# A change to a kernel

A Trainium2 kernel in raw Bass. Each change is traced through the code before it is run; then its result is given, and at the end why.

## The inputs

From the reference program:

~~~python
D_MODEL = 1024
BATCH = 1
SEQ = 256
DEPTH = 1
D_MIX = D_MODEL
D_CONV = D_MIX // 2
D_RET = D_MIX - D_CONV
N_RET_HEADS = 4
RET_HEAD_DIM = D_RET // N_RET_HEADS
CONV_WIDTH = 31
CHUNK = 128
D_FF = ((8 * D_MODEL // 3 + 255) // 256) * 256
D_PLE = 256
ROPE_BASE = 10000.0
EPS = 1e-6
D_IN = 2 * D_CONV + 4 * D_RET
DEPTH_2 = 2
GRID_W = 64
CTX_LEN = 256
N_MIXERS = 2
HEAD_DIM = 64
DA_HEADS = D_MODEL // (2 * HEAD_DIM)
NA_HEADS = D_MODEL // HEAD_DIM
NA_WIN_ROWS = 8
NA_WIN_COLS = 16
D_FF_2 = ((8 * D_MODEL + 3 * 256 - 1) // (3 * 256)) * 256
ROPE_THETA = 10000.0
Q_BLOCK = 128
_drawn_inputs = setup_inputs
def setup_inputs(seed=0):
    out = dict(first_inputs(seed))
    for name, value in second_inputs(seed + 1).items():
        if name != "x":
            out[name + "_2"] = value
    return out
def setup_inputs(seed=0):
    import zlib
    import numpy as np
    out = dict(_drawn_inputs(seed))
    spreads = {}
    factors = {'mix_pre_norm': 4.377,
     'conv_dw_b': 4.599,
     'conv_ln_w': 8.0,
     'conv_ln_b': 8.0,
     'mix_post_norm': 7.416,
     'ffn_pre_norm': 7.502,
     'ffn_post_norm': 8.0,
     'ple_post_norm': 8.0,
     'ada_b_2': 4.408,
     'norm_mix_2': 8.0,
     'norm_ffn_2': 5.067,
     'da_lambda_q1_2': 7.526,
     'da_lambda_k1_2': 8.0,
     'da_subln_2': 8.0,
     'na_rpb_2': 200.0,
     'norm_final_2': 23.274}
    for name, (base, spread) in spreads.items():
        noise = np.random.default_rng([zlib.crc32(name.encode()), seed]).standard_normal(out[name].shape)
        drawn = base * np.exp(spread * noise) if base else spread * noise
        out[name] = __import__('jax').numpy.asarray(drawn.astype(out[name].dtype))
    for name, factor in factors.items():
        out[name] = (out[name] * factor).astype(out[name].dtype)
    return out
~~~

## The kernel

This version passes the check below. Parts that the changes do not touch are left out, as marked.

~~~python
from contextlib import ExitStack
import numpy as np
import concourse.bass as bass
from concourse import mybir
F32 = mybir.dt.float32
F32R = mybir.dt.float32r
BF16 = mybir.dt.bfloat16
ALU = mybir.AluOpType
ACT = mybir.ActivationFunctionType
AX_X = mybir.AxisListType.X
P = 128
D = 1024
KT = D // P
SEQ = 256
NT = 2 * SEQ
FF = 2816
FT = FF // P
EPS = 1e-6
HALF = 4
SLOTS = 4
CONV_W = 31
CONV_T = 4
# ... lines 23 to 37 left out
def plan():
    out, step, pair = {}, 0, 0
# ... lines 40 to 44 left out
PH, STEPS = plan()
UNITS = 2 * STEPS
Q0, QP0 = 2 * PH["q0"].step0, PH["q0"].pair0
CHUNKS, CHUNK = 4, 6
# ... lines 49 to 55 left out
XL_COUNT = {"m0": 6 * KT, "f0": 8 * KT, "m1": 10 * KT, "f1": 11 * KT}
# ... lines 57 to 68 left out
ADA_SLOTS = 4
# ... lines 70 to 80 left out
def last_tenant(name, s):
    last = None
    for other, (_, slots, a0, units) in ADA_WOVEN.items():
        if other == name:
            return last
        if s < slots:
            last = max(a for a in range(a0, a0 + units) if (a - a0) % slots == s)
# ... lines 88 to 93 left out
def build(nc, wall, wada, cond, xin, pin, par, tab, tab_ret, tab_rope, tab_mask, rpb, out):
    with ExitStack() as ctx:
        sems = {}
        def S(name):
            if name not in sems:
                sems[name] = ctx.enter_context(nc.semaphore(name))
            return sems[name]
# ... lines 101 to 106 left out
        def at(name, shape, offset, dt=F32):
            size = 4 * int(np.prod(shape[1:]))
            assert offset + size <= base + arena_bytes, (name, offset + size - base - arena_bytes)
            return nc.alloc_sbuf_tensor_at(name, shape, dt, offset=offset)
        def sb(name, shape, dt=F32):
            o = cursor[0]
            cursor[0] = (o + 4 * int(np.prod(shape[1:])) + 31) // 32 * 32
            return at(name, shape, o, dt)
        class Region:
            def __init__(self, offset, size):
                self.o, self.end = offset, offset + size
            def take(self, name, shape, dt=F32):
                o = self.o
                self.o = (o + 4 * int(np.prod(shape[1:])) + 31) // 32 * 32
                assert self.o <= self.end, (name, self.o - self.end)
# ... lines 122 to 129 stand in the diff
        wh = sb("wh", [P, SLOTS, HALF, 256], F32R)
        wl = sb("wl", [P, SLOTS, HALF, 256], F32R)
        rstd = sb("rstd", [P, NT])
        ones = sb("ones", [P, P])
        ident = sb("ident", [P, P])
        mod = sb("mod", [P, 2, 48, 2])
        gsc = sb("gsc", [P, 2, 2, KT, 2])
        lam4 = sb("lam4", [P, 8])
        eps = sb("eps", [P, 1])
        idle = sb("idle", [P, 1])
        big_at = cursor[0]
        BIG = 4 * FT * NT * 2
        assert big_at + BIG <= base + arena_bytes, big_at + BIG - base - arena_bytes
        prm_at = (big_at + BIG + 31) // 32 * 32
        prm = at("prm", [P, NPAR], prm_at)
        sq = at("sq", [P, KT, NT], xs_at)
        fh = {SEQ: at("fh1", [P, FT, SEQ], big_at, F32R), NT: at("fh2", [P, FT, NT], big_at, F32R)}
        fl = {SEQ: at("fl1", [P, FT, SEQ], big_at + 4 * FT * SEQ, F32R),
# ... lines 148 to 153 stand in the diff
        up = r.take("up", [P, CONV_T, CONV_W - 1 + SEQ])
        cy = r.take("cy", [P, CONV_T, SEQ])
        sw = r.take("sw", [P, 8, SEQ])
        st = r.take("st", [P, RET_H, 384])
        on = r.take("on", [P, 2, RET_H, P])
# ... lines 159 to 161 left out
        csb = at("csb", [P, 2, D], big_at + BIG - 8 * D)
        ada = at("ada", [P, ADA_SLOTS, D], big_at + BIG - 8 * D - 4 * D * ADA_SLOTS)
        ada_late = at("ada_late", [P, 2, D], y_at + 8 * D)
        spare = (prm_at + 4 * PAT["lam"][0] + 31) // 32 * 32
        unread = nc.alloc_sbuf_tensor_at("unread", [P, D], BF16, offset=spare)
        assert r.o <= big_at + BIG - 8 * D - 4 * D * ADA_SLOTS and spare + 2 * D <= base + arena_bytes
        mix = at("mix", [P, KT, SEQ], y_at)
# ... lines 169 to 174 left out
        qk = r.take("qk", [P, 2, KT, NT])
        vv = r.take("vv", [P, 4, D])
        rope = r.take("rope", [P, 2, SEQ])
        qkr = r.take("qkr", [P, 2, 2, NT])
# ... lines 179 to 185 left out
        sww = at("sww", [P, 2, KT, SEQ], y_at)
        r = Region(big_at, BIG)
        q1 = r.take("q1", [P, KT, SEQ])
        k1 = r.take("k1", [P, KT, NT])
# ... lines 190 to 197 left out
        ps = ctx.enter_context(nc.psum_tensor("ps", [P, 8, 512], F32))
# ... lines 199 to 202 left out
        ada_used = S("ada_used")
        bank_free = S("bank_free")
        def pair_banks(j, n, wide=False):
# ... lines 206 to 210 left out
        def tile_bank(j, o, n, wide=False):
            return ps[:, j, o * SEQ:o * SEQ + SEQ] if n == SEQ and not wide else ps[:, 2 * j + o, 0:n]
# ... lines 213 to 221 left out
        def run(eng, ph, body, peel=0):
# ... lines 223 to 229 left out
        def pair_done(eng, ph, i, pair):
            eng.wait_ge(units_done, i * (2 * ph.body) + (2 * ph.step0 + 2 * ph.per_pair * (pair + 1) + SLOTS))
# ... lines 232 to 268 left out
        def _(sp):
            def load(u_, slot, at_=None):
                sp.wait_ge(lo_ready, u_ + 1)
                sp.dma_start(raw[:, slot, :, :], wall[u_ if at_ is None else at_, :, :, :]).then_inc(landed[slot], 16)
            def swap_halves(j):
                sp.wait_ge(bank_free, QP0 + 3 * j + 2 + 2)
# ... lines 275 to 423 left out
        def _(act):
            def high(u_, n, slot):
                act.wait_ge(landed[slot], n * 16)
                act.wait_ge(units_done, u_ + 1)
                nc.scalar.activation(wh[:, slot, :, :], raw[:, slot, :, :], ACT.Copy).then_inc(hi_ready, 1)
# ... lines 429 to 456 left out
            def split(sem, count0, src, n, scale=None):
                for k in range(KT):
                    act.wait_ge(S(sem), count0 + k + 1)
                    nc.scalar.activation(xh[:, k, 0:n], src[:, k, 0:n], ACT.Copy,
                                         scale=1.0 if scale is None else scale[:, k:k + 1]).then_inc(S("xh_ready"), 1)
# ... lines 462 to 473 left out
            nc.scalar.activation(csb[:], csb[:], ACT.Silu).then_inc(S("cond_ready"), 1)
# ... lines 475 to 485 left out
            def take(ph, i, j, dst, src, func):
                pair_done(act, ph, i, j)
                act.wait_ge(bank_free, i * 2 + (ph.pair0 + j + 2))
                settled(act)
                nc.scalar.activation(dst, src, func).then_inc(bank_free, 1)
# ... lines 491 to 497 left out
            def take_qkg(i):
                gate = isinstance(i, int)
                if gate:
                    act.wait_ge(bank_free, PH["in_f"].pair0 + 4 + 2)
# ... lines 502 to 504 left out
                for j in range(2):
                    high_step(PH["in_f"], i, j)
                    take(PH["in_f"], i, j, u[:, bass.ds(i * 4 + (2 * j + 4), 2), :], pair_banks(j, SEQ),
                         ACT.Silu if gate else ACT.Copy)
            run(act, PH["in_f"], take_qkg, peel=1)
            for j in range(2):
                high_step(PH["in_v"], 0, j)
                take(PH["in_v"], 0, j, vb[:, :, 256 * j:256 * j + 256],
                     ps[:, 2 * j:2 * j + 1, :].rearrange("p a (b c) -> p (a b) c", b=2), ACT.Copy)
# ... lines 514 to 526 left out
            preload(ACT.Silu)
            act.wait_ge(S("ln_scaled"), 1)
            for c in range(CONV_T):
                nc.scalar.activation(mix[:, c, :], cy[:, c, :], ACT.Silu, scale=par_ap("ln_w", c, 1),
                                     bias=par_ap("ln_b", c, 1)).then_inc(S("mix_conv"), 1)
                act.wait_ge(S("mix_conv"), c + 1)
                nc.scalar.activation(xh[:, c, 0:SEQ], mix[:, c, :], ACT.Copy).then_inc(S("xh_ready"), 1)
            act.wait_ge(S("mix_ret"), 1)
            for c in range(CONV_T, KT):
                nc.scalar.activation(xh[:, c, 0:SEQ], mix[:, c, :], ACT.Copy).then_inc(S("xh_ready"), 1)
            act.wait_ge(S("ret_on"), 1)
            act.wait_ge(S("ln_root"), 1)
            condition_to(csb_ps)
            stream_only(PH["out"])
# ... lines 541 to 553 stand in the diff
                preload(ACT.Silu)
                run(act, ph, body)
            gate_up(PH["gu"], SEQ, 0)
            stream_only(PH["dn"])
            act.wait_ge(bank_free, PH["pp"].pair0 + 2)
            act.dma_start(ptf[:], pin).then_inc(S("p_in"), 16)
            root("fpost1", SEQ)
            act.wait_ge(S("ctx_in"), 16)
            norm("c0", h, NT, t0=SEQ)
            act.wait_ge(S("p_in"), 16)
            nc.scalar.activation(pth[:], ptf[:], ACT.Copy).then_inc(S("p_hi"), 1)
            high_step(PH["pp"], 0, 0)
            split("h_ready", KT, h, SEQ)
            def gate_e(i):
                ph = PH["pg"]
                for j in range(2):
                    high_step(ph, i, j)
                    pair_done(act, ph, i, j)
                    act.wait_ge(bank_free, i * 2 + (ph.pair0 + j + 1))
                    nc.scalar.activation(sil[:, j, :].rearrange("p (a b) -> p a b", a=2),
# ... lines 574 to 578 left out
            for l in range(2):
                if l == 0:
                    norm("m0", h, SEQ, 2 * KT)
                else:
                    root("m1", NT)
                split_shifted((2 + 2 * l) * KT, l, 0, NT)
# ... lines 585 to 592 left out
                if l == 0:
# ... lines 594 to 639 left out
                    act.wait_ge(S("osq_done"), 2 + 4 * DA_H)
                    nc.scalar.activation(ort[:], ort[:], ACT.Sqrt, scale=1.0 / P, bias=eps[:, 0:1]).then_inc(S("da_root"), 1)
                    for t in range(4):
                        for b in range(2):
                            act.wait_ge(S("o_t"), 2 * t + b + 1)
                            nc.scalar.activation(xh[:, 4 * b:4 * b + 4, t * P:t * P + P],
                                                 ps[:, b + 2 * (t % 2), :].rearrange("p (a b) -> p a b", a=4), ACT.Copy,
                                                 scale=par_ap("subln")).then_inc(S("oh_ready"), 1)
                else:
                    def nprobs(v):
                        for m in range(2):
                            act.wait_ge(S("npt_psum"), v * 2 + (m + 5))
                            act.wait_ge(S("npv_done"), v + 2)
                            nc.scalar.activation(pt1[:, m, :, :], ps[:, 4 + m, :].rearrange("p (a b) -> p a b", a=4), ACT.Copy)\
                                .then_inc(S("npt_ready"), 1)
                    act.wait_ge(bank_free, PH["wo1"].pair0 + 2)
# ... lines 656 to 666 left out
                    for t in range(2):
                        for b in range(2):
                            act.wait_ge(S("no_t"), 2 * t + b + 1)
                            nc.scalar.activation(xh[:, 4 * b:4 * b + 4, t * P:t * P + P].rearrange("p a (r c) -> p a r c", c=64),
                                                 ps[:, b + 2 * t, :].rearrange("p (a r c) -> p a r c", a=4, c=64)[:, :, :, ::-1],
                                                 ACT.Copy)\
                                .then_inc(S("oh_ready"), 1)
                n = NT if l == 0 else SEQ
                stream_only(PH[f"wo{l}"])
                root(f"f{l}", n)
# ... lines 677 to 683 stand in the diff
        def _(pe):
            def unit_ready(ph, i, j, half):
                c = 2 * (ph.step0 + j) + half
                pe.wait_ge(lo_ready, i * (2 * ph.body) + (c + 1 + SLOTS))
                return c % SLOTS
            def banks_ready(ph, i, pair):
                pe.wait_ge(bank_free, i * 2 + (ph.pair0 + pair + 1))
            def three(o, wa, wb, xa, xb, start, stop):
# ... lines 692 to 698 stand in the diff
                        if j % ph.per_pair == 0:
                            banks_ready(ph, i, pair)
                        for half in range(2):
                            slot = unit_ready(ph, i, j, half)
                            k0 = 2 * HALF * (j % ph.per_pair) + HALF * half
                            for o in range(2):
                                c = slice(o * P, o * P + P)
                                for kk in range(min(HALF, ktiles - k0)):
                                    k = k0 + kk
# ... lines 708 to 713 stand in the diff
                run(pe, ph, body)
            def tokens(ph, tiles):
                def body(i):
                    for j in range(2):
                        banks_ready(ph, i, j)
                        for half in range(2):
                            slot = unit_ready(ph, i, j, half)
                            for t in range(tiles):
                                o = ps[:, 2 * j + t // 2, (t % 2) * 256:(t % 2) * 256 + 256]
                                for kk in range(HALF):
                                    k = HALF * half + kk
                                    xa, xb = xh[:, k, t * P:t * P + P], xl[:, k, t * P:t * P + P]
                                    s0, s1_ = k == 0 and t % 2 == 0, k == KT - 1
                                    nc.tensor.matmul(o, xa, wh[:, slot, kk, :], start=s0, stop=False, skip_group_check=True)
                                    nc.tensor.matmul(o, xb, wh[:, slot, kk, :], start=False, stop=False, skip_group_check=True)
                                    mm = nc.tensor.matmul(o, xa, wl[:, slot, kk, :], start=False, stop=s1_,
                                                          skip_group_check=True)
                            mm.then_inc(units_done, 1)
                run(pe, ph, body)
            def norm_sum(name, n, t0=0):
# ... lines 734 to 736 left out
                if name in SUMMED:
                    pe.wait_ge(S("acc_ready"), 9 * list(SUMMED).index(name) + 9)
                    mm = nc.tensor.matmul(ps[:, 4, 0:n], ones[:], square_sums(name, n)[1], start=True, stop=True)
                else:
                    tiles = sum(KT for other in NORMS[:m] if other not in SUMMED)
                    for k in range(KT):
                        pe.wait_ge(S("sq_ready"), tiles + k + 1)
                        mm = nc.tensor.matmul(ps[:, 4, t0:n], ones[:], sq[:, k, t0:n], start=k == 0, stop=k == KT - 1)
                mm.then_inc(S("sum_ready"), 1)
# ... lines 746 to 751 left out
            features(PH["in_u"], SEQ, fresh=("xl_ready", 0, 1))
            features(PH["in_f"], SEQ)
# ... lines 754 to 756 left out
            pe.wait_ge(bank_free, PH["out"].pair0 + 2)
# ... lines 758 to 767 left out
            for c in range(CONV_T):
                mm = nc.tensor.matmul(ps[:, 4, 0:SEQ], ones[:], cy[:, c, :], start=c == 0, stop=c == CONV_T - 1)
            mm.then_inc(S("ln_sum"), 1)
            for hd in range(RET_H):
# ... lines 772 to 775 left out
                mm = nc.tensor.matmul(ps[:, 3, c], st[:, hd, 256:384], vb[:, 1, c], start=False, stop=True)
            mm.then_inc(S("ret_o"), 1)
            pe.wait_ge(S("dev_sq"), 1)
            for c in range(CONV_T):
                mm = nc.tensor.matmul(ps[:, 5, 0:SEQ], ones[:], sq[:, c, 0:SEQ], start=c == 0, stop=c == CONV_T - 1)
            mm.then_inc(S("ln_sum"), 1)
            pe.wait_ge(S("ret_on"), 1)
            for hd in range(RET_H):
                for t in range(2):
                    mm = nc.tensor.transpose(ps[:, hd // 2, (hd % 2) * 256 + t * P:(hd % 2) * 256 + t * P + P],
                                             on[:, t, hd, :], ident[:])
            mm.then_inc(S("ret_t"), 1)
# ... lines 788 to 798 left out
            for pair in range(4):
                pe.wait_ge(bank_free, ph.pair0 + pair + 1)
                for o in range(2 * pair, 2 * pair + 2):
                    for k in range(2):
                        mm = three(tile_bank(pair % 2, o % 2, SEQ), flat[k][0][:, o * P:o * P + P],
                                   flat[k][1][:, o * P:o * P + P], pth[:, k, :], ptl[:, k, :], k == 0 and o % 2 == 0, k == 1)
                if pair < 3:
                    mm.then_inc(S("pp_ready"), 1)
            mm.then_inc(units_done, 2)
            features(PH["pg"], SEQ, fresh=("xl_ready", 3 * KT, 1))
            norm_sum("ple1", SEQ)
            for l in range(2):
                n = NT if l == 0 else SEQ
                norm_sum(f"m{l}", NT if l else SEQ)
                if l == 1:
# ... lines 814 to 816 left out
                    pe.wait_ge(bank_free, PH["wo1"].pair0 + 2)
                if l == 0:
                    def project(n, part):
                        pair, m, half = n // 2, n % CHUNK // 2, n % 2
                        slot, b = (Q0 + n) % SLOTS, 2 * (pair % 2)
                        if part == 0:
                            if half == 0:
                                pe.wait_ge(bank_free, QP0 + pair + 1)
                            pe.wait_ge(lo_ready, Q0 + n + 1 + SLOTS)
                        if m < 2:
                            c = slice(part * P, part * P + P)
                            for kk in range(HALF):
                                k = HALF * half + kk
                                if part == 0 and pair == 0:
                                    pe.wait_ge(S("xl_ready"), XL_COUNT["m0"] - 2 * KT + 2 * (k + 1))
                                mm = three(ps[:, b + part, :], wh[:, slot, kk, c], wl[:, slot, kk, c], xh[:, k, :], xl[:, k, :],
                                           k == 0, k == KT - 1)
                        else:
                            for t in range(2 * part, 2 * part + 2):
                                o = ps[:, b + part, (t % 2) * 256:(t % 2) * 256 + 256]
                                for kk in range(HALF):
                                    k = HALF * half + kk
                                    xa, xb = xh[:, k, t * P:t * P + P], xl[:, k, t * P:t * P + P]
                                    nc.tensor.matmul(o, xa, wh[:, slot, kk, :], start=k == 0 and t % 2 == 0, stop=False,
                                                     skip_group_check=True)
                                    nc.tensor.matmul(o, xb, wh[:, slot, kk, :], start=False, stop=False, skip_group_check=True)
                                    mm = nc.tensor.matmul(o, xa, wl[:, slot, kk, :], start=False, stop=k == KT - 1,
                                                          skip_group_check=True)
                        if part == 1:
                            mm.then_inc(units_done, 1)
                    def reuse(w, sem, each):
                        if w == WOVEN + 1:
                            pe.wait_ge(bank_free, PH["wo0"].pair0 + 2)
                        elif w:
                            pe.wait_ge(S(sem), each * (w if w <= WOVEN else w - 1))
                    def scores(w):
# ... lines 853 to 856 left out
                        for m in range(2):
                            rows = slice(64 * m, 64 * m + 64)
                            if k3 < 2:
                                mm = nc.tensor.matmul(ps[:, b + m, :], qkr[rows, hh, 0, k3 * P:k3 * P + P],
                                                      qkr[rows, hh, 1, :], start=True, stop=True)
                            else:
                                for t in range(2):
                                    mm = nc.tensor.matmul(ps[:, b + m, t * 256:t * 256 + 256],
                                                          qkr[rows, hh, 0, SEQ + t * P:SEQ + t * P + P],
                                                          qkr[rows, hh, 1, SEQ:NT], start=True, stop=True)
                        mm.then_inc(S("s_ready"), 1)
                    def turn(w):
# ... lines 869 to 871 left out
                        for t in range(4):
                            mm = nc.tensor.transpose(ps[:, b, t * P:t * P + P], e2[:, q, 0, t * P:t * P + P], ident[:])
                        mm.then_inc(S("pt_psum"), 1)
                    def values(w):
                        q, head, k3, b = w % 2, w // 3, w % 3, 7 - 4 * set_of(w)
                        reuse(w, "o_taken", 1)
                        pe.wait_ge(bank_free, QP0 + 3 * (head // 2) + 3 + 2)
                        pe.wait_ge(S("pt_ready"), w + 1)
                        for t in range(1 if k3 < 2 else 2):
                            for c in range(4 if k3 < 2 else 2):
                                mm = nc.tensor.matmul(ps[:, b, t * P:t * P + P], pt[:, q, 2 * t + c, :],
                                                      vv[:, c if k3 < 2 else 2 + c, head * P:head * P + P], start=c == 0,
                                                      stop=c == (3 if k3 < 2 else 1))
                        mm.then_inc(S("pv_done"), 1)
# ... lines 886 to 904 left out
                    for t in range(4):
                        pe.wait_ge(S("da_scaled"), t + 1)
                        for b in range(2):
                            if t >= 2:
                                pe.wait_ge(S("ol_ready"), 2 * (t - 2) + b + 1)
                            for hd in range(4):
                                mm = nc.tensor.transpose(ps[:, b + 2 * (t % 2), hd * P:hd * P + P],
                                                         qk[:, 0, 4 * b + hd, t * P:t * P + P], ident[:])
                            mm.then_inc(S("o_t"), 1)
                    pe.wait_ge(S("ol_ready"), 8)
                else:
                    def nturn(v, q):
                        for m in range(2):
                            pe.wait_ge(S("ne_ready"), v * 2 + (m + 5))
                            pe.wait_ge(S("npt_ready"), v * 2 + (m + 1))
                            for c in range(4):
                                mm = nc.tensor.transpose(ps[:, 4 + m, c * P:c * P + P], e1[:, q, m, c * P:c * P + P], ident[:])
                            mm.then_inc(S("npt_psum"), 1)
                    def nvalues(v, tile, q):
                        pe.wait_ge(S("no_taken"), v + 1)
                        for m in range(2):
                            pe.wait_ge(S("npt_ready"), v * 2 + (m + 3))
                            for c in range(4):
                                mm = nc.tensor.matmul(ps[:, 6 + q, 64 * m:64 * m + 64], pt1[:, m, c, :],
                                                      v1[:, c, bass.ds(tile * P + 64 * m, 64)],
                                                      start=m == 0 and c == 0, stop=c == 3, skip_group_check=True)
                        mm.then_inc(S("npv_done"), 1)
                    def step(i, w):
                        if live(i, w, KT // 2, 4):
# ... lines 934 to 937 left out
                            for m in range(2):
                                rows = slice(64 * m, 64 * m + 64)
                                mm = nc.tensor.matmul(ps[:, 2 * q + m, :], qks[rows, b, t * P:t * P + P], qks[rows, b, SEQ:],
                                                      start=True, stop=True)
                            mm.then_inc(S("ns_ready"), 1)
# ... lines 943 to 947 left out
                    pe.wait_ge(S("no_taken"), 2 + NA_H)
                    for t in range(2):
                        for b in range(2):
                            for hd in range(4):
                                c = (4 * b + hd) * P
                                mm = nc.tensor.transpose(ps[:, b + 2 * t, hd * P:hd * P + P], o1[:, t, c:c + P], ident[:])
                            mm.then_inc(S("no_t"), 1)
# ... lines 955 to 968 stand in the diff
            for m in range(2):
                V.tensor_tensor(y[:, m, 0:64], par_ap("lam", 128 * m, 64), par_ap("lam", 128 * m + 64, 64), ALU.mult)\
                    .then_inc(S("lam_mul"), 1)
            dve.wait_ge(S("lam_mul"), 2)
            V.tensor_reduce(lam4[:, 0:2], y[:, 0:2, 0:64], AX_X, ALU.add).then_inc(S("lam_dot"), 1)
# ... lines 974 to 983 left out
            def scale_in(src, n, gain):
                def scaled(k):
                    V.tensor_tensor(y[:, k, 0:n], src[:, k, 0:n], rstd[:, 0:n], ALU.mult).then_inc(S("xr_ready"), 1)
                def low(k):
                    xh_count[0] += 1
                    dve.wait_ge(S("xh_ready"), xh_count[0])
                    V.scalar_tensor_tensor(xl[:, k, 0:n], y[:, k, 0:n], gain[:, k:k + 1], xh[:, k, 0:n].bitcast(F32),
                                           ALU.mult, ALU.subtract).then_inc(S("xl_ready"), 1)
                lagged(scaled, low, 2)
            def modulate(l, w, n):
# ... lines 994 to 999 left out
                def low(k):
                    for c, t in enumerate(parts):
                        xh_count[0] += 1
                        dve.wait_ge(S("xh_ready"), xh_count[0])
                        V.scalar_tensor_tensor(xl[:, k, t], y[:, k, t], mod[:, l, section(l, 3 * w) + k, c:c + 1],
                                               xh[:, k, t].bitcast(F32), ALU.add, ALU.subtract).then_inc(S("xl_ready"), 1)
                lagged(scaled, low, 2)
            mod_flat = mod[:].rearrange("p l t c -> p (l t) c")
            def condition(ph, i, j):
# ... lines 1009 to 1014 left out
                for s in range(per * j, per * j + per):
# ... lines 1016 to 1018 left out
                    dve.wait_ge(ada_used, i * (2 * per) + (a0 + s + ADA_SLOTS))
# ... lines 1020 to 1026 left out
                    ins.then_inc(ada_used, 1)
            def modulation(l, parts):
                last_row = l * ADA_UNITS + max(section(l, part) for part in parts) + KT
                dve.wait_ge(ada_used, last_row + ADA_SLOTS)
# ... lines 1031 to 1036 left out
                for w, name in enumerate(("n_mix", "n_ffn")):
                    if 1 + 3 * w in parts:
                        o = section(l, 1 + 3 * w)
                        V.scalar_tensor_tensor(gsc[:, l, w, :, :], mod[:, l, o:o + KT, :], 1.0,
                                               par_ap(name, l * KT, KT).unsqueeze(2).to_broadcast([P, KT, 2]),
                                               ALU.add, ALU.mult).then_inc(S("gsc_ready"), 1)
                dve.wait_ge(S("gsc_ready"), 2 * (l + 1))
            def low_of(src, n):
                for k in range(KT):
                    xh_count[0] += 1
                    dve.wait_ge(S("xh_ready"), xh_count[0])
                    V.tensor_tensor(xl[:, k, 0:n], src[:, k, 0:n], xh[:, k, 0:n].bitcast(F32), ALU.subtract)\
                        .then_inc(S("xl_ready"), 1)
            def add_normed(src, gain):
# ... lines 1051 to 1053 left out
                def add(k):
                    post[0] += 1
                    dve.wait_ge(S("post_scaled"), post[0])
                    V.tensor_tensor(h[:, k, 0:SEQ], h[:, k, 0:SEQ], src[:, k, 0:SEQ], ALU.add).then_inc(S("h_ready"), 1)
# ... lines 1058 to 1061 left out
            def add_squares(name, n, ph, i, j, src):
# ... lines 1063 to 1066 left out
                dve.wait_ge(bank_free, i * 2 + (ph.pair0 + j + 3))
# ... lines 1068 to 1070 left out
                V.tensor_tensor(acc, acc, new[:, 0, :], ALU.add).then_inc(S("acc_ready"), 1)
                dve.wait_ge(S("acc_ready"), i * 4 + (9 * m + 2 * j + 2))
                V.tensor_tensor(acc, acc, new[:, 1, :], ALU.add).then_inc(S("acc_ready"), 1)
            post = [0]
            def take(ph, n, dst, falling=False, norm=None, scale=1.0, wide=False):
                def body(i):
                    for j in range(2):
                        condition(ph, i, j)
                        pair_done(dve, ph, i, j)
                        src, to = pair_banks(j, n, wide), dst[:, bass.ds(i * 4 + 2 * j, 2), 0:n]
# ... lines 1081 to 1083 left out
                        V.tensor_scalar(to, src, scale, None, ALU.mult).then_inc(bank_free, 1)
# ... lines 1085 to 1087 left out
            def take_tokens(ph, tiles, dst):
                def body(i):
                    for j in range(2):
                        condition(ph, i, j)
                        pair_done(dve, ph, i, j)
                        V.tensor_scalar(dst[:, :, bass.ds(i * 512 + 256 * j, 256)],
                                        ps[:, 2 * j:2 * j + tiles // 2, :].rearrange("p a (b c) -> p (a b) c", b=2),
                                        1.0, None, ALU.mult).then_inc(bank_free, 1)
                run(dve, ph, body)
            def take_gated(ph, n, l, w, norm):
                def body(i):
                    for j in range(2):
                        condition(ph, i, j)
                        pair_done(dve, ph, i, j)
                        for o in range(2):
                            for c in range(n // SEQ):
                                t = slice(c * SEQ, c * SEQ + SEQ)
                                k = i * 4 + (2 * j + o)
                                g = mod[:, l, bass.ds(i * 4 + (2 * j + o + section(l, 2 + 3 * w)), 1), c:c + 1].rearrange("p a b -> p (a b)")
                                hk = h[:, bass.ds(k, 1), t].rearrange("p a b -> p (a b)")
                                ins = V.scalar_tensor_tensor(hk, tile_bank(j, o, n)[:, t], g, hk, ALU.mult, ALU.add)
                        ins.then_inc(bank_free, 1)
# ... lines 1110 to 1122 stand in the diff
                                        fh[n][:, f1, :].rearrange("p a b -> p (a b)").bitcast(F32),
                                        ALU.subtract).then_inc(S("f_lo"), 1)
                run(dve, ph, body)
            recip("pre1", SEQ)
            scale_in(h, SEQ, par_ap("mix_pre"))
            ph = PH["in_u"]
            for j in range(2):
                condition(ph, 0, j)
            for j in range(2):
                pair_done(dve, ph, 1, j)
                dve.wait_ge(bank_free, ph.pair0 + 4 + j)
                V.tensor_tensor(up[:, 2 * j:2 * j + 2, CONV_W - 1:], pair_banks(j, SEQ), u[:, 2 * j:2 * j + 2, :],
                                ALU.mult).then_inc(bank_free, 1)
            dve.wait_ge(bank_free, ph.pair0 + 4 + 2)
            for c in range(CONV_T):
                V.tensor_scalar(conv_ps[:, c, :], up[:, c, 0:SEQ], par_ap("conv_w", c * CONV_W, 1), par_ap("conv_b", c, 1),
                                ALU.mult, ALU.add).then_inc(S("conv_tap"), 1)
            cw0 = PAT["conv_w"][0]
            with dve.Fori(1, CONV_W - 1) as i:
                for c in range(CONV_T):
                    dve.wait_ge(S("conv_tap"), i * CONV_T + (c - CONV_T + 1))
                    V.scalar_tensor_tensor(conv_ps[:, c, :], up[:, c, bass.ds(i, SEQ)], prm[:, bass.ds(i + (cw0 + c * CONV_W), 1)],
                                           conv_ps[:, c, :], ALU.mult, ALU.add).then_inc(S("conv_tap"), 1)
            last = CONV_W - 1
            for c in range(CONV_T):
                dve.wait_ge(S("conv_tap"), last * CONV_T + (c - CONV_T + 1))
                V.scalar_tensor_tensor(cy[:, c, :], up[:, c, last:last + SEQ], par_ap("conv_w", c * CONV_W + last, 1),
                                       conv_ps[:, c, :], ALU.mult, ALU.add).then_inc(S("conv_tap"), 1)
# ... lines 1151 to 1155 left out
            V.tensor_tensor(u[:, 10:12, :], u[:, 10:12, :], sw[:, 6:8, :], ALU.add).then_inc(S("ret_k_roped"), 1)
# ... lines 1157 to 1160 left out
            for c in range(CONV_T):
                ins = V.scalar_tensor_tensor(cy[:, c, :], ps[:, 4, 0:SEQ], -1.0 / 512, cy[:, c, :], ALU.mult, ALU.add)
            ins.then_inc(S("dev_ready"), 1)
            dve.wait_ge(S("ret_sq"), 1)
            V.tensor_reduce(ssq[:], on[:].rearrange("p a b c -> p (a b) c"), AX_X, ALU.add).then_inc(S("ret_ssq"), 1)
# ... lines 1166 to 1196 left out
            for pair in range(4):
                if pair < 3:
                    dve.wait_ge(S("pp_ready"), pair + 1)
                else:
                    dve.wait_ge(units_done, 2 * ph.step0 + 2 + SLOTS)
                V.tensor_copy(ppo[:, 2 * pair:2 * pair + 2, :], pair_banks(pair % 2, SEQ)).then_inc(bank_free, 1)
            def gated_e(i):
                ph = PH["pg"]
                for j in range(2):
# ... lines 1206 to 1208 left out
                    V.tensor_tensor(pp2, pp2, sil[:, j, :].rearrange("p (a b) -> p a b", a=2), ALU.mult).then_inc(bank_free, 1)
# ... lines 1210 to 1215 left out
            for l in range(2):
# ... lines 1217 to 1221 left out
                if l == 0:
                    def take_pair(pair):
                        j, m, b = pair // 3, pair % 3, 2 * (pair % 2)
                        dve.wait_ge(units_done, Q0 + 2 * pair + 2 + SLOTS)
                        src = ps[:, b:b + 2, :]
                        if m < 2:
                            V.tensor_scalar(qk[:, m, 2 * j:2 * j + 2, :], src, 1.0, None, ALU.mult).then_inc(bank_free, 1)
                        else:
                            V.tensor_scalar(vv[:, :, 256 * j:256 * j + 256], src.rearrange("p a (b c) -> p (a b) c", b=2),
                                            1.0, None, ALU.mult).then_inc(bank_free, 1)
# ... lines 1232 to 1257 left out
                    def squares(w):
                        head, k3 = w // 3, w % 3
                        dve.wait_ge(S("o_taken"), w + 1)
                        for t in range(1 if k3 < 2 else 2):
                            dve.wait_ge(S("osq_done"), head * 4 + (k3 + t + 1))
                            o_ = qk[:, 0, head, (k3 + t) * P:(k3 + t) * P + P]
                            V.scalar_tensor_tensor(osq[:, (k3 + t) % 2, :], o_, 1.0, o_, ALU.mult, ALU.mult,
                                                   accum_out=ort[:, k3 + t, head:head + 1]).then_inc(S("osq_done"), 1)
# ... lines 1266 to 1293 left out
                    for t in range(4):
                        for b in range(2):
                            dve.wait_ge(S("oh_ready"), 2 * t + b + 1)
                            x_ = (slice(None), slice(4 * b, 4 * b + 4), slice(t * P, t * P + P))
                            V.scalar_tensor_tensor(xl[x_], ps[:, b + 2 * (t % 2), :].rearrange("p (a b) -> p a b", a=4),
                                                   par_ap("subln"), xh[x_].bitcast(F32), ALU.mult, ALU.subtract)\
                                .then_inc(S("ol_ready"), 1)
                else:
                    take(PH["q1"], SEQ, q1, falling=True, scale=0.125, wide=True)
                    take(PH["k1"], NT, k1)
                    dve.wait_ge(S("bias_in"), 16 * 16)
                    dve.wait_ge(S("mask_in"), 16)
                    for t in range(2):
                        V.tensor_tensor(bias[:, t, :, :], bias[:, t, :, :], mask[:].unsqueeze(1).to_broadcast([P, NA_H, SEQ]),
                                        ALU.add).then_inc(S("masked"), 1)
                    take_tokens(PH["v1"], 4, v1)
                    dve.wait_ge(S("masked"), 2)
                    def nmax(i, w):
# ... lines 1312 to 1314 left out
                        pair = ps[:, 2 * q:2 * q + 2, :]
                        link(V.tensor_tensor(pair[:, :, 0:SEQ], pair[:, :, 0:SEQ], bias[:, t, heads, :], ALU.add))
                        link(V.tensor_reduce(sm1[:, r4, 0:2], pair, AX_X, ALU.max))
                        V.tensor_scalar(sm1[:, r4, 2:4], sm1[:, r4, 0:2], -1.0, None, ALU.mult).then_inc(S("ns_max"), 1)
                    def ntake(i, w):
# ... lines 1320 to 1322 left out
                        V.tensor_tensor(o1[:, t, bass.ds(i * 256 + (w // 2) * P, P)].rearrange("p (m c) -> p m c", m=2),
                                        ps[:, 6 + q, 0:P].rearrange("p (m c) -> p m c", m=2),
                                        sm1[:, r4, 6:8].unsqueeze(2).to_broadcast([P, 2, 64]), ALU.mult).then_inc(S("no_taken"), 1)
# ... lines 1326 to 1331 left out
                    for t in range(2):
                        for b in range(2):
                            dve.wait_ge(S("oh_ready"), 8 + 2 * t + b + 1)
                            x_ = (slice(None), slice(4 * b, 4 * b + 4), slice(t * P, t * P + P))
                            V.tensor_tensor(xl[x_].rearrange("p a (r c) -> p a r c", c=64),
                                            ps[:, b + 2 * t, :].rearrange("p (a r c) -> p a r c", a=4, c=64)[:, :, :, ::-1],
                                            xh[x_].bitcast(F32).rearrange("p a (r c) -> p a r c", c=64), ALU.subtract).then_inc(S("nol_ready"), 1)
# ... lines 1339 to 1345 stand in the diff
            recip("final", SEQ)
            for k in range(KT):
                V.scalar_tensor_tensor(y[:, k, 0:SEQ], h[:, k, 0:SEQ], par_ap("final", k, 1), rstd[:, 0:SEQ], ALU.mult, ALU.mult)\
                    .then_inc(S("final_ready"), 1)
def tiles_of(w):
    k, n = w.shape
# ... lines 1352 to 1355 left out
def gate_up_tiles(g, u):
    both = np.stack([g.reshape(D, FT, P), u.reshape(D, FT, P)], axis=2)
# ... lines 1358 to 1393 left out
def kernel(**inputs):
# ... lines 1395 to 1403 left out
    for l in range(2):
# ... lines 1405 to 1409 left out
        gu = g["ffn_w_gate_up_2"][l]
# ... lines 1411 to 1439 left out
~~~

## The check

Each version is built for the chip and then run in the instruction-level simulator with its race detector on. The run must end, and the outputs must be finite and agree with the reference within bounds. A version can fail by a data race, a semaphore race, a deadlock, NaN or inf, wrong values, a read of memory that it has not written, or a refusal by the build. The simulator fills memory that was never written with NaN and refuses most reads of bytes that still belong to an earlier tile.

## Change 1, to the kernel above

~~~diff
--- before.py
+++ after.py
@@ -122,8 +122,8 @@
                 return at(name, shape, o, dt)
         h = sb("h", [P, KT, NT])
         xs_at = cursor[0]
-        xh = sb("xh", [P, KT, NT], F32R)
-        xl = sb("xl", [P, KT, NT], F32R)
+        xhl = sb("xhl", [P, 2, KT, NT], F32R)
+        xh, xl = xhl[:, 0, :, :], xhl[:, 1, :, :]
         y = sb("y", [P, KT, NT])
         y_at = cursor[0] - 4 * KT * NT
         raw = sb("raw", [P, SLOTS, HALF, 256])
@@ -148,6 +148,7 @@
               NT: at("fl2", [P, FT, NT], big_at + 4 * FT * NT, F32R)}
         sil = at("sil", [P, 2, NT], y_at)
         ft = at("ft", [P, 2, NT], y_at + 8 * NT)
+        half_b = at("half_b", [P, 2, SEQ], y_at + 16 * NT)
         r = Region(big_at, BIG)
         u = r.take("u", [P, 16, SEQ])
         vb = r.take("vb", [P, 2, 512])
@@ -541,13 +542,17 @@
             root("post1", SEQ)
             norm("fpre1", h, SEQ, 0)
             split("xr_ready", KT, y, SEQ, par_ap("ffn_pre"))
-            def gate_up(ph, n, f0):
+            def gate_up(ph, n, f0, join=False):
                 def body(i):
                     for j in range(2):
                         high_step(ph, i, j)
                         pair_done(act, ph, i, j)
+                        if join:
+                            act.wait_ge(S("halves_added"), i * 2 + (j + 1))
+                            nc.scalar.activation(half_b[:], ps[:, 2 * j:2 * j + 2, SEQ:NT], ACT.Copy).then_inc(S("half_copied"), 1)
+                            act.wait_ge(S("halves_added"), i * 2 + (j + 2))
                         act.wait_ge(S("f_lo"), i * 2 + (f0 + j + 1))
-                        nc.scalar.activation(sil[:, j, 0:n], tile_bank(j, 0, n), ACT.Silu).then_inc(S("silu_ready"), 1)
+                        nc.scalar.activation(sil[:, j, 0:n], tile_bank(j, 0, n, join), ACT.Silu).then_inc(S("silu_ready"), 1)
                         act.wait_ge(bank_free, i * 2 + (ph.pair0 + j + 3))
                         settled(act)
                         nc.scalar.activation(fh[n][:, i * 2 + j, :], ft[:, j, 0:n], ACT.Copy).then_inc(S("f_hi"), 1)
@@ -677,7 +682,7 @@
                 split_shifted((3 + 2 * l) * KT, l, 3, n)
                 if l == 0:
                     condition_to(csb_late)
-                gate_up(PH[f"gu{l}"], n, FT * (l + 1))
+                gate_up(PH[f"gu{l}"], n, FT * (l + 1), l == 1)
                 stream_only(PH[f"dn{l}"], peel=l)
             root("final", SEQ)
         @block.tensor
@@ -692,7 +697,10 @@
                 nc.tensor.matmul(o, wa, xa, start=start, stop=False, skip_group_check=True)
                 nc.tensor.matmul(o, wa, xb, start=False, stop=False, skip_group_check=True)
                 return nc.tensor.matmul(o, wb, xa, start=False, stop=stop, skip_group_check=True)
-            def features(ph, n, a=xh, b=xl, ktiles=KT, fresh=None, wide=False):
+            def joined(o, wa, wb, x, k, last):
+                nc.tensor.matmul(o, wa, x[:, :, k, 0:SEQ], start=k == 0, stop=False, skip_group_check=True)
+                return nc.tensor.matmul(o[:, 0:SEQ], wb, x[:, 0, k, 0:SEQ], start=False, stop=k == last, skip_group_check=True)
+            def features(ph, n, a=xh, b=xl, ktiles=KT, fresh=None, wide=False, join=None):
                 def body(i):
                     for j in range(ph.body):
                         pair = j // ph.per_pair
@@ -708,6 +716,9 @@
                                     if fresh and o == 0 and pair == 0:
                                         sem, n0, each = fresh
                                         pe.wait_ge(S(sem), n0 + each * (k + 1))
+                                    if join is not None:
+                                        mm = joined(ps[:, 2 * pair + o, :], wh[:, slot, kk, c], wl[:, slot, kk, c], join, k, ktiles - 1)
+                                        continue
                                     mm = three(tile_bank(pair, o, n, wide), wh[:, slot, kk, c], wl[:, slot, kk, c],
                                                a[:, k, 0:n], b[:, k, 0:n], k == 0 and (n == NT or wide or o == 0), k == ktiles - 1)
                             mm.then_inc(units_done, 1)
@@ -955,14 +966,15 @@
                     pe.wait_ge(S("nol_ready"), 4)
                 features(PH[f"wo{l}"], n)
                 norm_sum(f"f{l}", n)
-                features(PH[f"gu{l}"], n, fresh=("xl_ready", XL_COUNT[f"f{l}"] - n // SEQ * KT, n // SEQ))
+                features(PH[f"gu{l}"], n, fresh=("xl_ready", XL_COUNT[f"f{l}"] - n // SEQ * KT, n // SEQ),
+                         join=xhl if l else None)
                 features(PH[f"dn{l}"], n, fh[n], fl[n], FT, fresh=("f_lo", 2 + FT * (l + 1), 1))
             norm_sum("final", SEQ)
         @block.vector
         def _(dve):
             link = Link(dve, "dve_link")
             V = nc.vector
-            for name, n in (("ada_used", ADA_SLOTS), ("bank_free", 2), ("f_lo", 2), ("osq_done", 2), ("npt_ready", 2), ("no_taken", 2)):
+            for name, n in (("ada_used", ADA_SLOTS), ("bank_free", 2), ("f_lo", 2), ("osq_done", 2), ("npt_ready", 2), ("no_taken", 2), ("halves_added", 1)):
                 dve.sem_inc(S(name), n)
             V.memset(up[:, :, 0:CONV_W - 1], 0.0)
             dve.wait_ge(S("prm_in"), 16)
@@ -1110,13 +1122,17 @@
                         add_squares(norm, n, ph, i, j, h[:, bass.ds(i * 4 + 2 * j, 2), 0:n])
                 clear_sums(norm, n)
                 run(dve, ph, body)
-            def gate_up(ph, n, f0):
+            def gate_up(ph, n, f0, join=False):
                 def body(i):
                     for j in range(2):
                         condition(ph, i, j)
+                        if join:
+                            dve.wait_ge(S("half_copied"), i * 2 + (j + 1))
+                            two = ps[:, 2 * j:2 * j + 2, 0:SEQ]
+                            V.tensor_tensor(two, two, half_b[:], ALU.add).then_inc(S("halves_added"), 1)
                         dve.wait_ge(S("f_lo"), i * 2 + (f0 + j + 1))
                         dve.wait_ge(S("silu_ready"), i * 2 + (f0 + j + 1))
-                        V.tensor_tensor(ft[:, j, 0:n], sil[:, j, 0:n], tile_bank(j, 1, n), ALU.mult).then_inc(bank_free, 1)
+                        V.tensor_tensor(ft[:, j, 0:n], sil[:, j, 0:n], tile_bank(j, 1, n, join), ALU.mult).then_inc(bank_free, 1)
                         dve.wait_ge(S("f_hi"), i * 2 + (f0 + j + 1))
                         f1 = bass.ds(i * 2 + j, 1)
                         V.tensor_tensor(fl[n][:, f1, :].rearrange("p a b -> p (a b)"), ft[:, j, 0:n],
@@ -1339,7 +1355,7 @@
                 take_gated(PH[f"wo{l}"], n, l, 0, f"f{l}")
                 recip(f"f{l}", n)
                 modulate(l, 1, n)
-                gate_up(PH[f"gu{l}"], n, FT * (l + 1))
+                gate_up(PH[f"gu{l}"], n, FT * (l + 1), l == 1)
                 if l == 0:
                     modulation(0, (5,))
                 take_gated(PH[f"dn{l}"], n, l, 1, ("m1", "final")[l])
~~~

### Trace

1. The hunks in order.
   - `xh`, `xl` become views of one `xhl` [P,2,KT,NT] F32R.
   - `half_b` [P,2,SEQ] is placed at `y_at + 16 * NT`.
   - ACT `gate_up` gains `join`: a copy of the upper half-banks to `half_b`, and semaphores `halves_added` and `half_copied`. Its `tile_bank` call becomes wide.
   - The ACT call passes `l == 1`.
   - PE gains `joined` and a `join` argument of `features`, with a branch inside the k loop, on banks `2 * pair + o`.
   - The PE call for `gu{l}` passes `xhl` when l is 1.
   - DVE gives `halves_added` an initial 1.
   - DVE `gate_up` adds `half_b` into `two` and reads `tile_bank(j, 1, n, join)`.
   - The DVE call passes `l == 1`.

2. Layout of `xhl`. Old `xh` was 4·8·512 = 16384 bytes, a multiple of 32, followed directly by `xl`. The new tensor is 32768 bytes with the same split. The cursor does not move, so `y_at` and `sq` at `xs_at` keep their places. `xh[:, k, 0:n]` and `xh[x_].bitcast(F32)` index a 3-D view exactly as they indexed the tensor. Same bytes.

3. Place of `half_b`. `sil` covers y bytes 0 to 4095, `ft` 4096 to 8191, and `half_b` 8192 to 10239; `y` is 16384 bytes. Two tenants share this range: `y[:, 4, :]` and `ada_late`, at `y_at + 8 * D` = `y_at` + 8192.
   - Is `y[:, 4, 0:SEQ]` still being read when ACT writes `half_b`? DVE `low(4)` in `modulate(1, 1, SEQ)` reads it and increments `xl_ready`. PE waits for `XL_COUNT["f1"] - 8 + k + 1` before k-tile k, up to k = 7. ACT then waits `pair_done` before the copy. Ordered.
   - Is `ada_late` live during `gu1`? The woven table is left out. What is printed is that `condition_to(csb_late)` and `modulation(0, (5,))` happen for l == 0 only. `modulate` and the section-5 gate of layer 1 need modulation work that no printed line places after `gu1` begins. Nothing printed shows a tenant there.

4. The joined matmuls. For o = 0, k = 0:
   - The first writes `ps[:, 2*pair, :]`, 512 columns, start=True, with moving `x[:, :, 0, 0:SEQ]`. That is two runs of 256 with step 8·512 = 4096 elements, which fits the 16-bit step.
   - Columns 0:256 get wh·xh and columns 256:512 get wh·xl. The second adds wl·xh to 0:256, where the first set the bits.
   - For k = 1..7 start is False, so both halves accumulate. 512 fp32 columns fill one bank exactly.
   - The output is [P,512] and the moving operand is [P,2,256]; element counts and traversal order agree. Whether the builder wants equal ranks is not settled by a printed line; the instruction itself takes step/count pairs.
   - Stop is set only on 0:256. The Trainium skill's PSUM page says `last_mm` has no observable effect, and `skip_group_check=True` is passed. Columns 256:512 are complete after k = 7.
   - The upper and lower halves sum to the same three products as `three`.

5. The `continue`. It sits after the fresh wait and after `mm = joined(...)`, so `mm.then_inc(units_done, 1)` still lands on the unit's last matmul. The skill says matmuls complete in program order, so unit counts and slot releases are unchanged.

6. Bank ownership changes: pair j of `gu1` used bank j and now uses 2j and 2j+1. The wait is `bank_free >= 2i + pair0 + pair + 1` with an initial 2, so two pairs may be open.
   - Inside `gu1`, i = 5, j = 0: all pairs up to i = 4, j = 0 are freed, and that pair held banks 0 and 1. The open pair holds 2 and 3. Disjoint.
   - Entry: `wo1`'s last pair is in bank 1, and `gu1` pair 0 writes bank 1 for o = 1. By count alone that pair need not be freed. Could PE overwrite it? The first matmul waits for `xl_ready` of f1. DVE raises that in `modulate(1, 1)`, which depends on the f1 norm, and `take_gated(wo1)` supplies the squares for that norm from the updated `h`. The reads of bank 1 are therefore finished. Banks 2 and 3 last held the `no_t` transposes, read before `nol_ready` reached 4, for which PE waited before `wo1`. Closed.
   - Exit: 22 pairs make 11 trips. `dn1` pair 0 writes bank 0 and needs pair 20 (banks 0, 1) freed. `dn1` pair 1 writes bank 1, also pair 20's. Closed. Norm sums use bank 4.

7. ACT and DVE handshake, by hand.
   - i=0, j=0: `halves_added` is 1; ACT wait 1 passes; the copy gives `half_copied` 1. DVE waits 1, adds, `halves_added` 2. ACT waits 2, does Silu, `silu_ready`. DVE waits for it, then multiplies.
   - i=0, j=1: ACT waits 2, copy gives 2, DVE adds to reach 3, ACT waits 3.
   - i=5, j=0: ACT waits 11 (ten adds plus 1), `half_copied` 11, then waits 12.
   - i=10, j=1: ACT waits 22, `half_copied` 22, add makes 23, ACT waits 23.
   
   Each wait names the exact value reached by one producer; no other increment meets it.

8. Could this cycle? ACT's earlier work at (i,j), `high_step` and `pair_done`, does not need DVE's add of that pair. DVE reaches the add once its previous `f_hi` wait passes, and ACT raises that `f_hi` before starting the next j. ACT's later `bank_free` wait is met by the multiply, which needs only `silu_ready` and an older `f_lo`. No cycle in the printed waits.

9. Memory order around the add.
   - `half_b` written by ACT, read by DVE after `half_copied`; rewritten only after `halves_added` counts that read.
   - DVE writes `two` in bank 2j+1, then reads it for `ft` on the same engine. Program order alone would not cover this. The `silu_ready` wait does, since ACT raised it only after waiting for that add's `halves_added`.
   - Collision: the ACT copy reads both banks before the add starts; Silu reads bank 2j after the add is complete; the multiply starts after Silu. PE is in the other bank pair. No two engines share a bank.

10. Legality. The add has one PSUM input and one SBUF input, fp32 output in PSUM: allowed. The in-place operand is the same pattern. The ACT copy reads [P,2,256] from PSUM into SBUF. `half_b` and `two` are both [P,2,256].

11. Other callers. `gu` and `gu0` leave `join` false; `tile_bank(j, 0, n, False)` equals the old call. `dn1` still uses `fh[SEQ]`, `fl[SEQ]` with `three`. The wide form for n = SEQ yields `ps[:, 2j+o, 0:256]`, the summed half.

12. Weighing. No fault follows from printed lines. The riskiest access is `gu1` pair 0 writing bank 1, the last bank of `wo1`; the fresh `xl_ready` wait closes it. The DVE read after its own PSUM write is closed by `silu_ready`. What remains open is the builder's view of a 3-D moving operand against a flat output, and the left-out schedule of `ada_late`. The forecast is a pass.

Verdict before the run: it passes the check (chance of passing: 84 in 100).

### Result

The version passed the check. It also gave the right result on a Trainium2 chip.

## Why change 1 passed

A near version failed with a data race:

~~~text
PsumBankConflict: PSUM bank conflict (core 0): DVE READ(ps) and the earlier Activation READ(ps) both use PSUM bank 0, partitions 0-31, and nothing orders them: the earlier instruction is Activation instruction #717 and engine DVE is only synchronized with Activation instructions through #716.
Prior Instruction I-2730 : ACT Activation wait:S[f_lo]>=R[Activation_tmp_2727] out=[dt.float32@sil_69_set:[[1024, 128], [1, 256]]] in=[dt.float32@ps_set:[[4096, 128], [1, 256]], 0, 1, 0] func=ActivationFunctionType.Silu  update:S[silu_ready]++1
[cut]
~~~

From that version to this one:

~~~diff
--- before.py
+++ after.py
@@ -551,5 +551,5 @@
                             act.wait_ge(S("halves_added"), i * 2 + (j + 1))
                             nc.scalar.activation(half_b[:], ps[:, 2 * j:2 * j + 2, SEQ:NT], ACT.Copy).then_inc(S("half_copied"), 1)
-                            act.wait_ge(S("halves_added"), i * 2 + (j + 1))
+                            act.wait_ge(S("halves_added"), i * 2 + (j + 2))
                         act.wait_ge(S("f_lo"), i * 2 + (f0 + j + 1))
                         nc.scalar.activation(sil[:, j, 0:n], tile_bank(j, 0, n, join), ACT.Silu).then_inc(S("silu_ready"), 1)
~~~

The narrow place is the time when ACT and DVE take turns on the same bank pair. DVE adds in place over `two = ps[:, 2 * j:2 * j + 2, 0:SEQ]`. ACT then runs Silu from `tile_bank(j, 0, n, join)`, which is bank 2j, so Silu must follow the completed add.

`halves_added` starts at 1 and gains 1 per pair. `act.wait_ge(S("halves_added"), i * 2 + (j + 1))` before the copy is met once the previous pair's add is done. For i=0, j=0 it asks for 1, the initial value. The second wait, `i * 2 + (j + 2)`, asks for 2, which only this pair's add supplies.

The near version repeated `j + 1`, already satisfied, so Silu could run beside the add. Its message fits: Activation #717 is the Silu on `ps`. DVE is synchronized only through #716, likely the `half_copied` copy. The DVE READ of bank 0 is likely the add's read of `two`.

The rule comes from the message and the PSUM page of the Trainium skill: two engines on one bank and quadrant must be ordered, reads against reads included. The `silu_ready` wait, raised after that add, also orders DVE's own read of its sum.

At entry to `gu1`, the `fresh` wait on `xl_ready` keeps PE out of bank 1 until `wo1` is read. A version without that wait was not run.

The trace in hindsight. The forecast was right. Steps 7 and 9 decided it: the exact values of `halves_added` (1, 2, 3; 11, 12; 22, 23) recount correctly, and Silu is placed after the finished add.

Step 3 is false where it says "Two tenants share this range". `sww` is also at `y_at`, with 4·2·8·256 = 16384 bytes, so it covers bytes 8192 to 10239 too.

Step 12 ranked the entry to bank 1 as riskiest; the near version broke at the second `halves_added` wait, which steps 7 and 9 had closed.

The pass settles the build's acceptance of the 3-D moving operand against a flat output, left open in steps 4 and 12. It also shows no harmful overlap with `ada_late`, which step 3 rested on left-out lines.

To carry over. When two engines take turns on one PSUM bank through a counter that starts above zero, check that the wait after the handover asks for a value that only this turn's increment reaches, not one already met before it.
